# A change to a kernel

A Trainium2 kernel in raw Bass for eight cores. Each change is traced through the code before it is run; then its result is given, and at the end why.

## The inputs

From the reference program:

~~~python
D_MODEL = 1024
BATCH = 16
SEQ = 2048
DEPTH = 2
N_META = 16
HEAD_DIM = 64
N_Q_HEADS = D_MODEL // HEAD_DIM
N_KV_HEADS = N_Q_HEADS // 4
GQA_GROUP = N_Q_HEADS // N_KV_HEADS
WINDOW = 128
BLOCK = 128
POOL_WINDOWS = (2, 4, 8, 16)
N_POOL_GROUPS = len(POOL_WINDOWS)
POOL_GROUP_DIM = D_MODEL // N_POOL_GROUPS
D_FF = ((8 * D_MODEL // 3 + 255) // 256) * 256
N_MIXERS = 2
N_ATTN_LAYERS = (DEPTH + 1) // N_MIXERS
N_POOL_LAYERS = DEPTH // N_MIXERS
QKV_DIM = (N_Q_HEADS + 2 * N_KV_HEADS) * HEAD_DIM
RMS_EPS = 1e-6
NEG_INF = -1e30
kernel_name = 'hybrid_window_gqa_multiscale_pool_macaron'
def setup_inputs(seed: int = 0) -> dict:
    key = jax.random.key(seed)
    ks = jax.random.split(key, 16)
    nrm = jax.random.normal
    f32 = jnp.float32
    return {
        'x': nrm(ks[0], (BATCH, SEQ, D_MODEL), f32),
        'meta_tokens': nrm(ks[1], (N_META, D_MODEL), f32),
        'ffn_norm': 1.0 + 0.02 * nrm(ks[2], (DEPTH, 2, D_MODEL), f32),
        'w_gate_up': nrm(ks[3], (DEPTH, 2, D_MODEL, 2 * D_FF), f32) * D_MODEL ** -0.5,
        'w_down': nrm(ks[4], (DEPTH, 2, D_FF, D_MODEL), f32) * D_FF ** -0.5,
        'mixer_norm': 1.0 + 0.02 * nrm(ks[5], (DEPTH, D_MODEL), f32),
        'w_qkv': nrm(ks[6], (N_ATTN_LAYERS, D_MODEL, QKV_DIM), f32) * D_MODEL ** -0.5,
        'q_norm': 1.0 + 0.02 * nrm(ks[7], (N_ATTN_LAYERS, HEAD_DIM), f32),
        'k_norm': 1.0 + 0.02 * nrm(ks[8], (N_ATTN_LAYERS, HEAD_DIM), f32),
        'sink_logit': nrm(ks[9], (N_ATTN_LAYERS, N_Q_HEADS), f32),
        'w_o': nrm(ks[10], (N_ATTN_LAYERS, N_Q_HEADS * HEAD_DIM, D_MODEL), f32) * (N_Q_HEADS * HEAD_DIM) ** -0.5,
        'w_pool_in': nrm(ks[11], (N_POOL_LAYERS, D_MODEL, D_MODEL), f32) * D_MODEL ** -0.5,
        'w_pool_group': nrm(ks[12], (N_POOL_LAYERS, N_POOL_GROUPS, POOL_GROUP_DIM, POOL_GROUP_DIM), f32) * POOL_GROUP_DIM ** -0.5,
        'pool_scale': 1.0 + 0.02 * nrm(ks[13], (N_POOL_LAYERS, D_MODEL), f32),
        'w_pool_out': nrm(ks[14], (N_POOL_LAYERS, D_MODEL, D_MODEL), f32) * D_MODEL ** -0.5,
    }
~~~

## The kernel

This version passes the check below. Parts that the changes do not touch are left out, as marked.

~~~python
import numpy as np
from contextlib import ExitStack
import concourse.bass as bass
import concourse.mybir as mybir
from concourse.bass_utils import run_bass_kernel_spmd
F32 = mybir.dt.float32
BF16 = mybir.dt.bfloat16
AF = mybir.ActivationFunctionType
ALU = mybir.AluOpType
AX = mybir.AxisListType
D = 1024
SEQ = 2048
NM = 16
L = SEQ + NM
KC = 8
NJ = 22
EPS = 1e-6
# ... lines 18 to 21 left out
    def __init__(self, name, lo=None, hi=None, grp=None, excl=False):
# ... lines 23 to 28 left out
        self.lo = lo
        self.hi = hi
        self.ov = []
class Op:
    __slots__ = ("idx", "eng", "thr", "fn", "dur", "deps", "sem", "inc", "nbytes", "val", "end", "done", "tag")
    def __init__(self, idx, eng, thr, fn, dur, deps, sem, inc, nbytes):
        self.idx = idx
        self.eng = eng
        self.thr = thr
        self.fn = fn
        self.dur = dur
        self.deps = deps
        self.sem = sem
        self.inc = inc
        self.nbytes = nbytes
# ... lines 44 to 50 stand in the diff
    def __init__(self):
        self.ops = []
        self.tag = ""
        self.bufs = []
        self.semkeys = []
    def buf(self, name, lo=None, size=None, grp=None, excl=False):
        b = Buf(name, lo, None if lo is None else lo + size, grp, excl)
        if lo is not None:
            for o in self.bufs:
                if o.lo < b.hi and b.lo < o.hi and (grp is None or o.grp != grp):
                    o.ov.append(b)
                    b.ov.append(o)
            self.bufs.append(b)
        return b
    def _add(self, eng, thr, fn, dur, reads, writes, sem, inc, nbytes, also):
# ... lines 66 to 83 left out
        op = Op(idx, eng, thr, fn, dur, deps, sem, inc, nbytes)
# ... lines 85 to 95 left out
    def op(self, eng, thr, fn, dur, reads=(), writes=(), also=False):
        return self._add(eng, thr, fn, dur, reads, writes, eng, 1, 0, also)
    def dma(self, eng, thr, semkey, items, nbytes, reads=(), writes=()):
        if semkey not in self.semkeys:
            self.semkeys.append(semkey)
        dur = (0.6 if eng == "pool" else 0.06) * len(items)
        return self._add(eng, thr, items, dur, reads, writes, semkey, 16 * len(items), nbytes, False)
# ... lines 103 to 167 left out
    def emit(self, order, block, semobj, last):
        ops = self.ops
        def run(e, h):
            known = {}
            for o in order[e]:
# ... lines 173 to 183 left out
                if o.nbytes:
                    for dst, src in o.fn:
                        h.dma_start(out=dst, in_=src).then_inc(semobj[o.sem], 16)
# ... lines 187 to 194 left out
        def _(h):
            run("pe", h)
        @block.scalar
        def _(h):
            run("act", h)
        @block.vector
        def _(h):
            run("dve", h)
        @block.gpsimd
        def _(h):
# ... lines 205 to 207 left out
def t_dve(n):
    return 0.16 + n / 960.0
def t_act(n):
    return 0.2 + n / 1200.0
KS = 4
JS = [(0, 4), (4, 8), (8, 12), (12, 17), (17, 22)]
U0 = [(0, 400), (400, 384), (784, 256)]
U1 = [(1040, 512), (1552, 512)]
# ... lines 216 to 224 stand in the diff
        return nc.dram_tensor(name, list(shape), F32, kind="ExternalInput").ap()
    xT = din("xT", [2, 128, KC, L])
    wgu = din("wgu", [4, 128, NJ, 2048])
    wd = din("wd", [4, 128, KC, NJ * 128])
    cst_d = din("cst", [128, 208])
# ... lines 230 to 234 left out
    wq_d = din("wq", [128, KC, D])
# ... lines 236 to 244 left out
    R = Rec()
    with ExitStack() as st:
        ent = st.enter_context
        TOT = 220928
        sb = ent(nc.sbuf_tensor("sb", [128, TOT // 4], F32))
        ps = ent(nc.psum_tensor("ps", [128, 8, 512], F32))
        def carve(off, nbytes, dt=F32):
            a = sb[:, off // 4:(off + nbytes) // 4]
            return a.bitcast(BF16) if dt == BF16 else a
# ... lines 254 to 256 left out
            def take(self, nbytes, dt=F32):
                off = self.at
                self.at += (nbytes + 31) // 32 * 32
                assert self.at <= TOT, (self.at, TOT)
                return off, carve(off, nbytes, dt)
        ar = Area(0)
        _, CST = ar.take(832)
        _, IDF = ar.take(512)
        _, IDB = ar.take(256, BF16)
        _, ONE = ar.take(256, BF16)
        gains = CST[:, 0:48].rearrange("p (g k) -> p g k", k=KC)
# ... lines 268 to 273 left out
        nhalf = CST[:, 139:140]
        invc = CST[:, 140:204].rearrange("p (g e) -> p g e", e=16)
        Bc = R.buf("cst")
        BPS = [R.buf("ps%d" % i, excl=True) for i in range(8)]
        XNo, XN = ar.take(KC * 1040 * 2, BF16)
        ACo, AC = ar.take(NJ * 1040 * 2, BF16)
        NW = 5
# ... lines 281 to 297 stand in the diff
        rot = {}
        def nxt(key, n):
            v = rot.get(key, 0)
            rot[key] = (v + 1) % n
            return v
        HB = {}
        def h_new(stage, s, t0, t1):
# ... lines 305 to 307 left out
        def h_bufs(stage, s, t0, t1, m=None):
            if stage < 0:
                return []
            out = []
            got = 0
            for a, b, bufs in HB[(stage, s)]:
                if a < t1 and t0 < b:
                    got += min(b, t1) - max(a, t0)
                    out += bufs if m is None else [bufs[m]]
            assert got == t1 - t0, (stage, s, t0, t1, got)
            return out
        def h_ap(stage, s, t0, t1):
# ... lines 320 to 339 stand in the diff
            blk = [(min(i * m, n - m), m) for i in range(nb)]
            i = nxt("rr", 2)
            ra, bra = RA[i]
            rb, brb = RB[i]
            def mm(h):
                for j, (a, w) in enumerate(blk):
                    for k in range(kc):
                        ins = h.matmul(ps[:w, bk, 508 + j:509 + j], lhsT=Sv[:, k, a:a + w], rhs=ONE[:, 0:1], start=(k == 0), stop=(k == kc - 1))
                return ins
            R.op("pe", thr, mm, 0.09 * nb * kc, reads=[bsq, Bc], writes=[BPS[bk]])
            R.op("dve", thr, lambda h: h.tensor_scalar(out=ra[:m, 0:nb], in0=ps[:m, bk, 508:508 + nb], scalar1=1.0 / D, scalar2=EPS, op0=ALU.mult, op1=ALU.add),
                 0.2, reads=[BPS[bk]], writes=[bra])
            R.op("pool", thr, lambda h: h.tensor_tensor(out=rb[:m, 0:nb], in0=ra[:m, 0:nb], in1=nhalf[:m, :].to_broadcast([m, nb]), op=ALU.pow),
                 0.6 + 0.15 * nb, reads=[bra, Bc], writes=[brb])
            def mt(h):
                for j, (a, w) in enumerate(blk):
                    ins = h.transpose(ps[:, bk, a:a + w], rb[:w, j:j + 1].to_broadcast([w, 128]), IDF[:w, :w])
                return ins
            R.op("pe", thr, mt, 0.25 * nb, reads=[brb, Bc], writes=[BPS[bk]])
        def ffn_unit(s, f, tiles, src, dst):
            t0 = tiles[0][0]
            R.tag = "ffn%d.%d.%d" % (s, f, t0 > 600)
            nt = sum(n for _, n in tiles)
            subs = subtiles(tiles)
            XV = XN[:, 0:KC * nt].rearrange("p (k t) -> p k t", k=KC)
            AV = AC[:, 0:NJ * nt].rearrange("p (j t) -> p j t", j=NJ)
            kx = ("x", nt)
            if kx not in XNB:
                XNB[kx] = [R.buf("xn", XNo, KC * 1040 * 2, "xn%d" % nt) for _ in subs]
                ACB[kx] = [[R.buf("ac", ACo + 2 * (j * nt + a - t0), 2 * n, "ac%d" % nt) for a, n in tiles] for j in range(NJ)]
# ... lines 370 to 387 stand in the diff
                        t_dve(n), reads=[bhn, BPS[nb], Bc], writes=[bx[i]], also=k > 0)
            def xbufs(a, n):
                return [bx[i] for i, (c, m) in enumerate(subs) if c < a + n and a < c + m]
            for j in range(NJ):
                w = nxt("w", NW)
                Wv = Wt[w][1][:, 0:2048].rearrange("p (g k c) -> p g k c", g=2, k=KC)
                R.dma("pool", "W", "w%d" % w, [(Wt[w][1][:, 0:2048], wgu[f, :, j, :])], 128 * 2048 * 4, reads=[H1[1][1]] if first and j == 1 else [H1[4][1]] if first and j == 2 else [], writes=[BW[w]])
                for ti, (a, n) in enumerate(tiles):
                    pg = nxt("gu", 2)
                    for g in range(2):
                        for k0 in range(0, KC, KS):
                            def mm(h, g=g, pg=pg, a=a, n=n, Wv=Wv, k0=k0):
                                for k in range(k0, k0 + KS):
                                    ins = h.matmul(ps[:, 2 * pg + g, :n], lhsT=Wv[:, g, k, :], rhs=XV[:, k, a - t0:a - t0 + n], start=(k == 0), stop=(k == KC - 1))
                                return ins
                            R.op("pe", "F", mm, t_pe(*[n] * KS), reads=[BW[w]] + xbufs(a, n), writes=[BPS[2 * pg + g]])
                    t = nxt("t", NT)
                    T = Tt[t][1]
                    R.op("act", "F", lambda h, pg=pg, n=n, T=T: h.activation(out=T[:, :n], in_=ps[:, 2 * pg, :n], func=AF.Tanh, scale=0.5),
                         t_act(n), reads=[BPS[2 * pg]], writes=[BT[t]])
                    R.op("dve", "F", lambda h, pg=pg, n=n, T=T: h.scalar_tensor_tensor(out=T[:, :n], in0=T[:, :n], scalar=1.0, in1=ps[:, 2 * pg, :n], op0=ALU.add, op1=ALU.mult),
                         t_dve(n), reads=[BT[t], BPS[2 * pg]], writes=[BT[t]])
                    R.op("dve", "F", lambda h, pg=pg, n=n, T=T, j=j, a=a: h.tensor_tensor(out=AV[:, j, a - t0:a - t0 + n], in0=T[:, :n], in1=ps[:, 2 * pg + 1, :n], op=ALU.mult),
                         t_dve(n), reads=[BT[t], BPS[2 * pg + 1]], writes=[ACB[kx][j][ti]])
            hb = h_new(dst, s, t0, t0 + nt)
            for m in range(KC):
                w = nxt("w", NW)
                Wv = Wt[w][1][:, 0:2816].rearrange("p (j c) -> p j c", j=NJ)
                R.dma("pool", "W", "w%d" % w, [(Wt[w][1][:, 0:2816], wd[f, :, m, :])], 128 * 2816 * 4, writes=[BW[w]])
                r = nxt("r", NR)
                Rv = Rt[r][1][:, 0:nt]
                R.dma("sp", "R", "rl%d" % r, [(Rv, h_ap(src, s, t0, t0 + nt)[:, m, :])], 128 * nt * 4, reads=h_bufs(src, s, t0, t0 + nt, m), writes=[BR[r]])
                for ti, (a, n) in enumerate(tiles):
                    bk = nxt("dn", 3)
                    for j0, j1 in JS:
                        def mm(h, j0=j0, j1=j1, bk=bk, a=a, n=n, Wv=Wv):
                            for j in range(j0, j1):
                                ins = h.matmul(ps[:, bk, :n], lhsT=Wv[:, j, :], rhs=AV[:, j, a - t0:a - t0 + n], start=(j == 0), stop=(j == NJ - 1))
                            return ins
                        R.op("pe", "F", mm, t_pe(*[n] * (j1 - j0)), reads=[BW[w]] + [ACB[kx][j][ti] for j in range(j0, j1)], writes=[BPS[bk]])
                    R.op("dve", "F", lambda h, bk=bk, a=a, n=n, Rv=Rv: h.scalar_tensor_tensor(
# ... lines 429 to 437 stand in the diff
            return a, R.buf(name, off, nbytes)
        Ko, Kt = am.take(2 * L * 2, BF16)
        Kt = Kt.rearrange("p (r t) -> p r t", r=2)
        Vo, Vt = am.take(17 * 512, BF16)
        Vt = Vt.rearrange("p (b r x d) -> p b r x d", b=17, r=2, x=2)
# ... lines 443 to 445 left out
        QKV0 = am.at
        BK = [R.buf("K%d" % b, Ko, 4 * L, "K") for b in range(17)]
        BV = [R.buf("V%d" % b, Vo, 17 * 512, "V") for b in range(17)]
        aq = Area(QKV0)
        WQ, BWQ = mtake(aq, "wq", 16384, BF16)
        WQ = WQ.rearrange("p (k c) -> p k c", k=KC)
        WKV, BWKV = mtake(aq, "wkv", 8192, BF16)
# ... lines 453 to 460 stand in the diff
        KN = [mtake(aq, "kn%d" % i, 1024) for i in range(2)]
        QS = [mtake(aq, "qs%d" % i, 2048, BF16) for i in range(2)]
        CX = [mtake(aq, "cx%d" % i, 128) for i in range(2)]
        CY = [mtake(aq, "cy%d" % i, 128) for i in range(2)]
        at = Area(QKV0)
        WO, BWO = mtake(at, "wo", 16384, BF16)
        WO = WO.rearrange("p (k c) -> p k c", k=KC)
# ... lines 468 to 470 left out
        BMM, Bbmm = mtake(at, "bmm", 64)
        NB0, Bnb0 = mtake(at, "nb0", 64)
        QT = [mtake(at, "qt%d" % i, 2048, BF16) for i in range(2)]
        TM = [mtake(at, "tm%d" % i, 6144) for i in range(2)]
        TMM, BTMM = mtake(at, "tmm", 2048)
        PT = [mtake(at, "pt%d" % i, 3072, BF16) for i in range(4)]
        PM = [mtake(at, "pm%d" % i, 1024, BF16) for i in range(2)]
# ... lines 478 to 484 stand in the diff
            R.tag = "qkv%d" % s
            R.dma("pool", "MW", "mwq", [(WQ, wq_d)], 128 * 8192 * 4, reads=[XNB[("x", 1040)][4]] if first else [], writes=[BWQ])
            R.dma("pool", "MW", "mwkv", [(WKV, wkv_d)], 128 * 4096 * 4, writes=[BWKV])
            if first:
                R.op("dve", "M", lambda h: h.memset(Km, 0.0), 0.3, writes=[BKm])
                R.op("dve", "M", lambda h: h.memset(Vm, 0.0), 0.3, writes=[BVm])
            blocks = [(0, 16)] + [(16 + 128 * i, 128) for i in range(16)]
            def qkv(b):
                ks, nk = blocks[b]
                i = b % 2
                hq, bhq = HQ[i]
                Hb = hq[:, 0:KC * nk].rearrange("p (k t) -> p k t", k=KC)
# ... lines 497 to 518 stand in the diff
                            ins = h.matmul(ps[:nk, bk, :], lhsT=xv[:, k, :], rhs=W_[:, k, c0:c0 + 512], start=(k == 0), stop=(k == KC - 1))
                        return ins
                    R.op("pe", "M", mm, t_pe(*[512] * 8), reads=[bxq, bw], writes=[BPS[bk]])
                    R.op("act", "M", lambda h, bk=bk, r0=r0: h.activation(out=raw[:nk, r0:r0 + 512], in_=ps[:nk, bk, :], func=AF.Copy),
                         t_act(512), reads=[BPS[bk]], writes=[braw], also=bk < 6)
                yield
# ... lines 525 to 534 stand in the diff
                kn, bkn = KN[i]
                qn, bqn = QN[i]
# ... lines 537 to 544 stand in the diff
                qs, bqs = QS[i]
                qv = qs[:, 0:8 * nk]
                def mk(h):
                    for r in range(2):
                        ins = h.transpose(ps[:, 6, 128 * r:128 * r + nk], kn[:nk, 128 * r:128 * r + 128], IDF[:nk, :nk])
                    return ins
                R.op("pe", "M", mk, 0.6, reads=[bkn, Bc], writes=[BPS[6]])
                tb = ps[:, 7, :].bitcast(BF16)
                def mq(h):
                    for c in range(8):
                        ins = h.transpose(tb[:, 128 * c:128 * c + nk], qn[:nk, 128 * c:128 * c + 128], IDB[:nk, :nk])
# ... lines 556 to 563 left out
                if b == 0:
                    for r in range(2):
                        for x in range(2):
                            lo = 64 * x
# ... lines 568 to 629 left out
                    def mm(h, bks=bks, kks=kks, nk=nk):
                        for x in range(2):
                            ins = h.matmul(ps[:nk, bks[x], :W], lhsT=Kt[64 * x:64 * x + 64, p, kks:kks + nk], rhs=qv[64 * x:64 * x + 64, p * W:p * W + W], start=True, stop=True)
                        return ins
# ... lines 634 to 662 left out
                    def mm(h, r=r, kb=kb, last=last):
                        for bk in (6, 7):
                            for x in range(2):
                                kv = 2 * p + x
                                if r == 0:
                                    w = (Vm if bk == 6 else ONE[:, 0:64])[32 * kv:32 * kv + 32, :]
                                    ins = h.matmul(ps[64 * x:64 * x + 64, bk, :W], lhsT=w, rhs=pm[32 * kv:32 * kv + 32, :W], start=True, stop=False,
                                                   tile_position=(32 * kv, 64 * x))
                                else:
                                    nk = blocks[kb][1]
                                    w = Vt[:nk, kb, p, x, :] if bk == 6 else ONE[:nk, 0:64]
                                    pt = PT[o["pt"][x]][0]
                                    ins = h.matmul(ps[64 * x:64 * x + 64, bk, :W], lhsT=w, rhs=pt[:nk, (r - 1) * 512:(r - 1) * 512 + W], start=False, stop=last,
                                                   tile_position=(0, 64 * x))
                        return ins
# ... lines 678 to 691 left out
            def fin(o, ri):
                b, nq, p = o["b"], o["nq"], o["p"]
                W = 4 * nq
                rd, brd = RD[ri]
                g0 = 0 if b == 0 else (b - 1) // 2 * 256 + 16
                ng = 16 if b == 0 else 256
# ... lines 698 to 701 left out
                R.op("dve", "M", lambda h: h.tensor_tensor(
                    out=ov[:, 4 * p:4 * p + 4, a0:a0 + nq], in0=od[:, :W].rearrange("p (g a) -> p g a", g=4), in1=rd[:, :W].rearrange("p (g a) -> p g a", g=4), op=ALU.mult),
                    t_dve(W), reads=[bod, brd], writes=[BOT], also=not first_o)
                if p == 1 and b % 2 == 0:
                    oproj(g0, ng, ov)
# ... lines 707 to 713 stand in the diff
                    def mm(h, m=m, bk=bk):
                        for c in range(8):
                            ins = h.matmul(ps[:, bk, :ng], lhsT=WO[:, c, 128 * m:128 * m + 128], rhs=ov[:, c, :], start=(c == 0), stop=(c == 7))
                        return ins
# ... lines 718 to 724 stand in the diff
            for qb, p in work:
                cur = scores(qb, p, prev)
                if fins is not None:
                    fin(*fins)
                fins = None
# ... lines 730 to 737 left out
        ap_ = Area(MIX)
        WI, BWI = mtake(ap_, "wi", 16384, BF16)
        WI = WI.rearrange("p (k c) -> p k c", k=KC)
        WP, BWP = mtake(ap_, "wp", 16384, BF16)
        WP = WP.rearrange("p (k c) -> p k c", k=KC)
# ... lines 743 to 755 stand in the diff
        WT, BWT = mtake(aw, "wt", 16384, BF16)
        WT = WT.rearrange("p (k c) -> p k c", k=KC)
        WG, BWG = mtake(aw, "wg", 4096, BF16)
        WG = WG.rearrange("p (k c) -> p k c", k=KC)
        SC, BSC = mtake(aw, "sc", 4096)
        def poolmix(s):
            src, dst = 3, 4
# ... lines 763 to 767 left out
            for m in range(KC):
                for gg in range(2):
                    bk = 4 + nxt("p", 4)
                    def mm(h, m=m, gg=gg, bk=bk):
                        for g2 in range(2):
                            g = 2 * gg + g2
                            for kk in range(2):
                                ins = h.matmul(ps[:, bk, 256 * g2:256 * g2 + 256], lhsT=WT[:, 2 * g + kk, 128 * m:128 * m + 128], rhs=WG[:, 2 * g + kk, :],
                                               start=(kk == 0), stop=(kk == 1))
                        return ins
# ... lines 778 to 802 stand in the diff
                    hw = 1 << g
                    ui = ch % 2
                    U, bu = UU[ui]
                    bk = 4 + nxt("p", 4)
                    def mm(h, ch=ch, bk=bk, n=n, Xv=Xv):
                        for k in range(KC):
                            ins = h.matmul(ps[:, bk, :n], lhsT=WI[:, k, 128 * ch:128 * ch + 128], rhs=Xv[:, k, :], start=(k == 0), stop=(k == KC - 1))
                        return ins
# ... lines 811 to 818 left out
                    cur, bcur = U, bu
# ... lines 820 to 822 left out
                    while w_ <= hw:
                        T, bt = TT[lv % 2]
                        ln -= w_
                        R.op("dve", "M", lambda h, cur=cur, T=T, w_=w_, ln=ln: h.tensor_tensor(out=T[:, 0:ln], in0=cur[:, 0:ln], in1=cur[:, w_:w_ + ln], op=ALU.add),
                             t_dve(ln), reads=[bcur], writes=[bt])
                        cur, bcur = T, bt
                        w_ *= 2
# ... lines 830 to 836 stand in the diff
                        R.op("dve", "M", lambda h, U=U, ch=ch, hw=hw, Pv=Pv: h.tensor_tensor(out=Pv[:, ch, 0:hw], in0=PS_[:, 0:hw], in1=U[:, 8:8 + hw], op=ALU.subtract),
                             0.15, reads=[BPSM, bu], writes=[BPL[ch]])
                    if o1 == L and hw > 1:
                        nr = hw - 1
                        tb = no - nr
                        R.op("dve", "M", lambda h, cur=cur, g=g, hw=hw, nr=nr, tb=tb: h.tensor_tensor(out=PS_[:, 0:nr], in0=cur[:, 8 + tb - hw:8 + tb - hw + nr], in1=invc[:, g, 8:8 + nr], op=ALU.mult),
# ... lines 843 to 846 left out
                for m in range(KC):
                    ri = nxt("pr", 6)
                    rv, brv = PR[ri]
                    R.dma("sp", "ML", "pr%d" % ri, [(rv[:, 0:no], h_ap(src, s, o0, o1)[:, m, :])], 128 * no * 4, reads=h_bufs(src, s, o0, o1, m), writes=[brv])
                    bk = 4 + nxt("p", 4)
                    def mm(h, m=m, bk=bk, no=no, Pv=Pv):
                        for c in range(8):
                            ins = h.matmul(ps[:, bk, :no], lhsT=WP[:, c, 128 * m:128 * m + 128], rhs=Pv[:, c, :], start=(c == 0), stop=(c == 7))
                        return ins
# ... lines 856 to 862 stand in the diff
            for tiles in ((U0L if f == 3 else U0), U1):
                ffn_unit(s, f, tiles, src, dst)
        ffn(0, 0)
        ffn(1, 0)
# ... lines 867 to 880 left out
        sems = {k: ent(nc.semaphore("s_" + k)) for k in ["pe", "act", "dve", "pool", "sp"]}
# ... lines 882 to 967 left out
    for core in range(8):
# ... lines 969 to 977 left out
    res = run_bass_kernel_spmd(nc, in_maps, core_ids=list(range(8)))
    out = np.empty((16, SEQ, D), f)
    for core in range(8):
# ... lines 981 to 983 left out
~~~

## The check

Each version is built for the chip and then run in the instruction-level simulator with its race detector on. The run must end, and the outputs must be finite and agree with the reference within bounds. A version can fail by a data race, a semaphore race, a deadlock, NaN or inf, wrong values, a read of memory that it has not written, or a refusal by the build. The simulator fills memory that was never written with NaN and refuses most reads of bytes that still belong to an earlier tile. The race detector takes semaphore waits and drains, with what follows from them, as order. Queue order serves between TensorE's matmuls and transposes, except in the row-tile case below; on another engine it does not order a compute instruction's write after an earlier compute instruction's read, whatever the distance. It also counts as data races, when nothing orders them, two engines on one PSUM bank and 32-partition quadrant, reads included; two matmuls from different row tiles of one tiling mode into one bank and quadrant; and two Pool instructions in which different Q7 cores both read or both write the same 16 partitions, the cores being counted from each operand's start partition. A wait on an engine's compute instruction covers its earlier compute instructions. Most reads of SBUF or PSUM bytes last written under another tensor's name are refused, padding included.

## Change 1, to the kernel above

~~~diff
--- before.py
+++ after.py
@@ -44,7 +44,7 @@
         self.val = None
         self.end = None
         self.done = False
-PRIO = {"C": 0, "MW": 1, "MQ": 1, "ML": 1, "MS": 2, "M": 3, "N": 4, "NL": 5, "R": 6, "S": 7, "W": 8, "F": 9}
+PRIO = {"C": 0, "Q": 5, "MW": 1, "MQ": 1, "MT": 4, "ML": 1, "MS": 2, "M": 3, "N": 4, "NL": 5, "R": 6, "S": 7, "W": 8, "F": 9}
 SEMLAT = 0.15
 LEAD = {("dve", "F"): 0.3, ("act", "F"): 0.3}
 class Rec:
@@ -216,9 +216,11 @@
 U0L = [(16, 512), (528, 512)]
 def subtiles(tiles):
     t0 = tiles[0][0]
-    n = sum(x for _, x in tiles)
-    s = 208 if n == 1040 else 256
-    return [(t0 + i, s) for i in range(0, n, s)]
+    if t0 == 0:
+        return [(0, 144), (144, 256), (400, 256), (656, 256), (912, 128)]
+    return [(t0 + i, 256) for i in range(0, 1024, 256)]
+def blocks_of(t0, t1):
+    return [(b, a, n) for b, a, n in [(0, 0, 16)] + [(i + 1, 16 + 128 * i, 128) for i in range(16)] if t0 <= a < t1]
 def build_program(ffns=4):
     nc = bass.Bass("TRN2", target_bir_lowering=False, dynamic_dma_scratch_size=8192)
     def din(name, shape):
@@ -281,17 +283,24 @@
         Wt = [ar.take(5632, BF16) for _ in range(NW)]
         NR = 3
         Rt = [ar.take(4160) for _ in range(NR)]
-        HNs = [(ar.take(8192)[1], R.buf("hn")) for _ in range(2)]
+        HN = (ar.take(8192)[1], R.buf("hn"))
         NT = 2
         Tt = [ar.take(2048) for _ in range(NT)]
         SQo, SQ = ar.take(4096, BF16)
-        _, SA = ar.take(2048)
+        FA = (ar.take(4160)[1], R.buf("fa"))
+        FS = [(ar.take(2080, BF16)[1], R.buf("fs")) for _ in range(2)]
+        MC, RC, BRC = {}, {}, {}
+        for k in range(5):
+            for s_ in range(2):
+                x = ar.take(136)[1]
+                MC[(k, s_)], RC[(k, s_)] = x[:, 0:17], x[:, 17:34]
+                BRC[(k, s_)] = [R.buf("rc") for _ in range(17)]
         RA = [(ar.take(32)[1], R.buf("ra")) for _ in range(2)]
         RB = [(ar.take(32)[1], R.buf("rb")) for _ in range(2)]
         BW = [R.buf("w%d" % i) for i in range(NW)]
         BR = [R.buf("r%d" % i) for i in range(NR)]
         BT = [R.buf("t%d" % i) for i in range(NT)]
-        BSQ, BSA = R.buf("sq"), R.buf("sa")
+        BSQ = R.buf("sq")
         XNB = {}
         ACB = {}
         MIX = ar.at
@@ -320,20 +329,61 @@
             return xT[s, :, :, t0:t1] if stage < 0 else hd[stage][s][:, :, t0:t1]
         H1 = [(carve(MIX + 12288 * i, 8192), R.buf("h1_%d" % i, MIX + 12288 * i, 8192)) for i in range(5)]
         S1 = [(carve(MIX + 12288 * i + 8192, 4096, BF16), R.buf("s1_%d" % i, MIX + 12288 * i + 8192, 4096)) for i in range(5)]
-        H1[0] = HNs[1]
+        H1[0] = HN
         for i in range(5):
-            Hv = H1[i][0][:, 0:KC * 208].rearrange("p (k t) -> p k t", k=KC)
-            R.dma("sp", "C", "h1_%d" % i, [(Hv, xT[0, :, :, 208 * i:208 * i + 208])], 128 * KC * 208 * 4, writes=[H1[i][1]])
+            a, n = subtiles(U0)[i]
+            Hv = H1[i][0][:, 0:KC * n].rearrange("p (k t) -> p k t", k=KC)
+            R.dma("sp", "C", "h1_%d" % i, [(Hv, xT[0, :, :, a:a + n])], 128 * KC * n * 4, writes=[H1[i][1]])
             if i == 0:
                 R.dma("sp", "C", "cst", [(CST, cst_d), (IDF, idn_d)], 150000, writes=[Bc])
         R.op("dve", "C", lambda h: h.memset(ONE, 1.0), 0.2, writes=[Bc], also=True)
         R.op("act", "C", lambda h: h.activation(out=SQ[:, 0:8], in_=ONE[:, 0:8], func=AF.Tanh), 1.5, reads=[Bc], writes=[BSQ])
         R.op("dve", "C", lambda h: h.tensor_copy(out=IDB, in_=IDF), 0.2, reads=[Bc], writes=[Bc])
-        def add_chunks(Sv, n, thr, bsq, sa, bsa):
-            av = sa[:, 0:2 * n].rearrange("p (k t) -> p k t", k=2)
-            for o, x, y, rd, wr, m in ((av, Sv[:, 0:2, :], Sv[:, 2:4, :], [bsq], bsa, 2 * n), (av, av, Sv[:, 4:6, :], [bsq, bsa], bsa, 2 * n),
-                                       (av, av, Sv[:, 6:8, :], [bsq, bsa], bsa, 2 * n), (Sv[:, 0, :], av[:, 0, :], av[:, 1, :], [bsa], bsq, n)):
-                R.op("pool", thr, lambda h, o=o, x=x, y=y: h.tensor_tensor(out=o, in0=x, in1=y, op=ALU.add), 0.3 + m * 0.0019, reads=rd, writes=[wr])
+        def stats(key, t0, t1, acc, bacc, bk, thr):
+            bl = blocks_of(t0, t1)
+            mc, rc, brc = MC[key], RC[key], [BRC[key][b] for b, _, _ in bl]
+            def mm(h):
+                for i, (b, a, n) in enumerate(bl):
+                    ins = h.matmul(ps[:n, bk, 500 + i:501 + i], lhsT=acc[:, a - t0:a - t0 + n], rhs=ONE[:, 0:1], start=True, stop=True)
+                return ins
+            R.op("pe", thr, mm, 0.07 * len(bl) + 0.1, reads=[bacc, Bc], writes=[BPS[bk]])
+            for i0, i1 in ([(0, 1)] if bl[0][2] == 16 else []) + [(sum(x[2] == 16 for x in bl), len(bl))]:
+                if i0 < i1:
+                    n, b = bl[i0][2], bl[i0][0]
+                    R.op("dve", thr, lambda h, i0=i0, i1=i1, n=n, b=b: h.tensor_scalar(
+                        out=mc[:n, b:b + i1 - i0], in0=ps[:n, bk, 500 + i0:500 + i1], scalar1=1.0 / D, scalar2=EPS, op0=ALU.mult, op1=ALU.add),
+                        0.2, reads=[BPS[bk]], writes=brc[i0:i1])
+                    R.op("pool", thr, lambda h, i0=i0, i1=i1, n=n, b=b: h.tensor_tensor(
+                        out=rc[:n, b:b + i1 - i0], in0=mc[:n, b:b + i1 - i0], in1=nhalf[:n, :].to_broadcast([n, i1 - i0]), op=ALU.pow),
+                        0.6 + 0.17 * (i1 - i0), reads=brc[i0:i1] + [Bc], writes=brc[i0:i1])
+        def square_add(m, src, bsrc, n, acc, ring, name, thr):
+            a_, ba = acc
+            if m == 0:
+                R.op("act", thr, lambda h: h.activation(out=a_[:, :n], in_=src, func=AF.Square), t_act(n), reads=[bsrc], writes=[ba])
+                return None
+            q_, bq = ring[nxt(name, 2)]
+            R.op("act", thr, lambda h: h.activation(out=q_[:, :n], in_=src, func=AF.Square), t_act(n), reads=[bsrc], writes=[bq])
+            o_, bo = (a_, ba) if m < KC - 1 else (q_, bq)
+            R.op("pool", thr, lambda h: h.tensor_tensor(out=o_[:, :n], in0=a_[:, :n], in1=q_[:, :n], op=ALU.add), 0.25 + 0.00145 * n, reads=[ba, bq], writes=[bo])
+            return q_, bq
+        def rows(key, t0, t1, bk, thr):
+            rc = RC[key]
+            todo = []
+            at = 0
+            for b, a, n in blocks_of(0, L):
+                if a < t1 and t0 < a + n:
+                    lo = max(0, t0 - a) // 32 * 32
+                    hi = min(n, t1 - a)
+                    todo.append((b, lo, hi, at))
+                    if not at:
+                        skip = t0 - (a + lo)
+                    at += hi - lo
+            def mt(h):
+                for b, lo, hi, at in todo:
+                    ins = h.transpose(ps[:, bk, at:at + hi - lo], rc[lo:hi, b:b + 1].to_broadcast([hi - lo, 128]), IDF[lo:hi, lo:hi])
+                return ins
+            R.op("pe", thr, mt, 0.22 * len(todo), reads=[BRC[key][x[0]] for x in todo] + [Bc], writes=[BPS[bk]])
+            return skip
         def rms_rows(Sv, n, bk, thr, bsq, kc=1):
             nb = -(-n // 128)
             m = -(-n // nb)
@@ -370,18 +420,18 @@
             bx = XNB[kx]
             first = (s, f, t0) == (0, 0, 0)
             for i, (a, n) in enumerate(subs):
-                hi = i if first else nxt("hn", 2)
-                (hn, bhn), (sq, bsq), nb = (HNs[hi], (SQ, BSQ), 3) if not first else (H1[i], S1[i], 3 + 4 * (i % 2))
+                (hn, bhn), (sq, bsq), nb = (HN, (SQ, BSQ), 3) if not first else (H1[i], S1[i], 3 + 4 * (i % 2))
                 Hv = hn[:, 0:KC * n].rearrange("p (k t) -> p k t", k=KC)
                 Sv = sq[:, 0:KC * n].rearrange("p (k t) -> p k t", k=KC)
                 if not first:
-                    R.dma("sp", "NL", "hn%d" % hi, [(Hv, h_ap(src, s, a, a + n))], 128 * KC * n * 4, reads=h_bufs(src, s, a, a + n), writes=[bhn])
-                for q in range(2):
-                    R.op("act", "N", lambda h, Hv=Hv, Sv=Sv, q=q: h.activation(out=Sv[:, 4 * q:4 * q + 4, :], in_=Hv[:, 4 * q:4 * q + 4, :], func=AF.Square),
-                         t_act(4 * n), reads=[bhn], writes=[bsq], also=q > 0)
-                if not first:
-                    add_chunks(Sv, n, "N", bsq, SA, BSA)
-                rms_rows(Sv, n, nb, "N", bsq, KC if first else 1)
+                    R.dma("sp", "NL", "hn", [(Hv, h_ap(src, s, a, a + n))], 128 * KC * n * 4, reads=h_bufs(src, s, a, a + n), writes=[bhn])
+                if src < 0:
+                    for q in range(2):
+                        R.op("act", "N", lambda h, Hv=Hv, Sv=Sv, q=q: h.activation(out=Sv[:, 4 * q:4 * q + 4, :], in_=Hv[:, 4 * q:4 * q + 4, :], func=AF.Square),
+                             t_act(4 * n), reads=[bhn], writes=[bsq], also=q > 0)
+                    rms_rows(Sv, n, nb, "N", bsq, KC)
+                else:
+                    rows((src, s), a, a + n, nb, "N")
                 for k in range(KC):
                     R.op("dve", "N", lambda h, k=k, a=a, n=n, Hv=Hv, nb=nb: h.scalar_tensor_tensor(
                         out=XV[:, k, a - t0:a - t0 + n], in0=Hv[:, k, :], scalar=gains[:, f, k:k + 1], in1=ps[:, nb, :n], op0=ALU.mult, op1=ALU.mult),
@@ -429,9 +479,13 @@
                         out=Rv[:, a - t0:a - t0 + n], in0=ps[:, bk, :n], scalar=0.25, in1=Rv[:, a - t0:a - t0 + n], op0=ALU.mult, op1=ALU.add),
                         t_dve(n), reads=[BPS[bk], BR[r]], writes=[BR[r]], also=ti > 0)
                 if dst < 5:
+                    acc = square_add(m, Rv, BR[r], nt, FA, FS, "fs", "Q")
+                if dst < 5:
                     R.dma("sp", "S", "rs%d" % r, [(hd[dst][s][:, m, t0:t0 + nt], Rv)], 128 * nt * 4, reads=[BR[r]], writes=[hb[m]])
                 else:
                     R.dma("sp", "S", "rs%d" % r, [(outT[s, :, m, t0 - NM:t0 - NM + nt], Rv)], 128 * nt * 4, reads=[BR[r]], writes=[hb[m]])
+            if dst < 5:
+                stats((dst, s), t0, t0 + nt, *acc, 3, "Q")
         am = Area(MIX)
         def mtake(area, name, nbytes, dt=F32):
             off, a = area.take(nbytes, dt)
@@ -453,8 +507,6 @@
         WKV = WKV.rearrange("p (k c) -> p k c", k=KC)
         HQ = [mtake(aq, "hq%d" % i, KC * 128 * 4) for i in range(2)]
         RAW = [mtake(aq, "raw%d" % i, 6144) for i in range(2)]
-        QA, BQA = mtake(aq, "qa", 1024)
-        SB = [mtake(aq, "sb%d" % i, 2048, BF16) for i in range(2)]
         XQ = [mtake(aq, "xq%d" % i, 2048, BF16) for i in range(2)]
         SF, BSF = mtake(aq, "sf", 2560, BF16)
         QN = [mtake(aq, "qn%d" % i, 2048, BF16) for i in range(2)]
@@ -478,7 +530,9 @@
         RD = [mtake(at, "rd%d" % i, 2048) for i in range(2)]
         OD = [mtake(at, "od%d" % i, 2048) for i in range(2)]
         OT, BOT = mtake(at, "ot", 8 * 256 * 2, BF16)
-        RS = [mtake(at, "res%d" % i, 1024) for i in range(8)]
+        RS = [mtake(at, "res%d" % i, 1024) for i in range(6)]
+        OA = mtake(at, "oa", 1024)
+        OS = [mtake(at, "os%d" % i, 512, BF16) for i in range(2)]
         BQD = [[R.buf("qd") for _ in range(17)] for _ in range(2)]
         def attention(s, first):
             src, dst = 0, 1
@@ -497,22 +551,15 @@
                 R.dma("sp", "ML", "hq%d" % i, [(Hb, h_ap(src, s, ks, ks + nk))], 128 * KC * nk * 4, reads=h_bufs(src, s, ks, ks + nk), writes=[bhq])
                 yield
                 raw, braw = RAW[i]
-                sb_, bsb = SB[i]
-                sv = sb_[:, 0:KC * nk].rearrange("p (k t) -> p k t", k=KC)
                 xq_, bxq = XQ[i]
                 xv = xq_[:, 0:KC * nk].rearrange("p (k t) -> p k t", k=KC)
-                R.op("act", "M", lambda h: h.activation(out=sv, in_=Hb, func=AF.Square), t_act(8 * nk), reads=[bhq], writes=[bsb])
                 R.op("dve", "M", lambda h: h.tensor_tensor(out=xv, in0=Hb, in1=gains[:, 4, :].rearrange("p (k o) -> p k o", o=1).to_broadcast([128, KC, nk]), op=ALU.mult),
                      t_dve(8 * nk), reads=[bhq, Bc], writes=[bxq])
-                add_chunks(sv, nk, "M", bsb, QA, BQA)
                 yield
-                R.op("pe", "M", lambda h: h.matmul(ps[:nk, 7, 0:1], lhsT=sv[:, 0, :], rhs=ONE[:, 0:1], start=True, stop=True), 0.1, reads=[bsb, Bc], writes=[BPS[7]])
                 cx, bcx = CX[i]
                 cy, bcy = CY[i]
-                R.op("dve", "M", lambda h: h.tensor_scalar(out=cx[:nk, 20:21], in0=ps[:nk, 7, 0:1], scalar1=1.0 / D, scalar2=EPS, op0=ALU.mult, op1=ALU.add),
-                     0.2, reads=[BPS[7]], writes=[bcx])
-                R.op("dve", "M", lambda h: h.tensor_scalar(out=cx[:nk, 21:22], in0=cx[:nk, 20:21], scalar1=64.0 * EPS, scalar2=None, op0=ALU.mult),
-                     0.2, reads=[bcx], writes=[bcx])
+                R.op("dve", "M", lambda h: h.tensor_scalar(out=cx[:nk, 20:21], in0=MC[(src, s)][:nk, b:b + 1], scalar1=64.0 * EPS, scalar2=None, op0=ALU.mult),
+                     0.2, reads=[BRC[(src, s)][b]], writes=[bcx])
                 for bk, W_, bw, c0, r0 in ((6, WKV, BWKV, 0, 1024), (4, WQ, BWQ, 0, 0), (5, WQ, BWQ, 512, 512)):
                     def mm(h, bk=bk, W_=W_, c0=c0):
                         for k in range(KC):
@@ -525,10 +572,10 @@
                 R.op("act", "M", lambda h: h.activation(out=SF[:nk, :], in_=raw[:nk, 0:1280], func=AF.Square), t_act(1280), reads=[braw], writes=[BSF])
                 R.op("dve", "M", lambda h: h.tensor_reduce(out=cx[:nk, 0:20], in_=SF[:nk, :].rearrange("p (h d) -> p h d", d=64), axis=AX.X, op=ALU.add),
                      t_dve(1280), reads=[BSF, bcx], writes=[bcx])
-                R.op("dve", "M", lambda h: h.tensor_scalar(out=cx[:nk, 0:20], in0=cx[:nk, 0:20], scalar1=cx[:nk, 21:22], scalar2=None, op0=ALU.add),
+                R.op("dve", "M", lambda h: h.tensor_scalar(out=cx[:nk, 0:20], in0=cx[:nk, 0:20], scalar1=cx[:nk, 20:21], scalar2=None, op0=ALU.add),
                      0.2, reads=[bcx], writes=[bcx])
-                R.op("pool", "M", lambda h: h.tensor_tensor(out=cy[:nk, 0:21], in0=cx[:nk, 0:21], in1=nhalf[:nk, :].to_broadcast([nk, 21]), op=ALU.pow),
-                     3.7, reads=[bcx, Bc], writes=[bcy])
+                R.op("pool", "M", lambda h: h.tensor_tensor(out=cy[:nk, 0:20], in0=cx[:nk, 0:20], in1=nhalf[:nk, :].to_broadcast([nk, 20]), op=ALU.pow),
+                     4.4, reads=[bcx, Bc], writes=[bcy])
                 yield
                 R.op("dve", "M", lambda h: h.tensor_tensor(out=cy[:nk, 0:20], in0=cy[:nk, 0:20], in1=cvec[:nk, :], op=ALU.mult),
                      0.2, reads=[bcy, Bc], writes=[bcy])
@@ -537,8 +584,8 @@
                 R.op("dve", "M", lambda h: h.tensor_tensor(out=kn[:nk, :].rearrange("p (h d) -> p h d", d=64), in0=raw[:nk, 1024:1280].rearrange("p (h d) -> p h d", d=64),
                                                            in1=cy[:nk, 16:20].rearrange("p (h o) -> p h o", o=1).to_broadcast([nk, 4, 64]), op=ALU.mult),
                      t_dve(256), reads=[braw, bcy], writes=[bkn])
-                R.op("act", "M", lambda h: h.activation(out=Vt[:nk, b, :, :, :].rearrange("p r x d -> p (r x d)"), in_=raw[:nk, 1280:1536], func=AF.Identity, scale=cy[:nk, 20:21]),
-                     t_act(256) + 0.1, reads=[braw, bcy], writes=[BV[b]])
+                R.op("act", "M", lambda h: h.activation(out=Vt[:nk, b, :, :, :].rearrange("p r x d -> p (r x d)"), in_=raw[:nk, 1280:1536], func=AF.Identity, scale=RC[(src, s)][:nk, b:b + 1]),
+                     t_act(256) + 0.1, reads=[braw, BRC[(src, s)][b]], writes=[BV[b]])
                 R.op("dve", "M", lambda h: h.tensor_tensor(out=qn[:nk, :].rearrange("p (h d) -> p h d", d=64), in0=raw[:nk, 0:1024].rearrange("p (h d) -> p h d", d=64),
                                                            in1=cy[:nk, 0:16].rearrange("p (h o) -> p h o", o=1).to_broadcast([nk, 16, 64]), op=ALU.mult),
                      t_dve(1024), reads=[braw, bcy], writes=[bqn])
@@ -707,7 +754,7 @@
             def oproj(g0, ng, ov):
                 hb = h_new(dst, s, g0, g0 + ng)
                 for m in range(KC):
-                    ri = nxt("res", 8)
+                    ri = nxt("res", 6)
                     rv, brv = RS[ri]
                     R.dma("sp", "ML", "res%d" % ri, [(rv[:, 0:ng], h_ap(src, s, g0, g0 + ng)[:, m, :])], 128 * ng * 4, reads=h_bufs(src, s, g0, g0 + ng, m), writes=[brv])
                     bk = 4 + nxt("s", 2)
@@ -718,7 +765,9 @@
                     R.op("pe", "M", mm, t_pe(*[ng] * 8), reads=[BWO, BOT], writes=[BPS[bk]])
                     R.op("dve", "M", lambda h, bk=bk, rv=rv: h.tensor_tensor(out=rv[:, 0:ng], in0=ps[:, bk, :ng], in1=rv[:, 0:ng], op=ALU.add),
                          t_dve(ng), reads=[BPS[bk], brv], writes=[brv])
+                    acc = square_add(m, rv[:, 0:ng], brv, ng, OA, OS, "os", "MT")
                     R.dma("sp", "MS", "ress%d" % ri, [(hd[dst][s][:, m, g0:g0 + ng], rv[:, 0:ng])], 128 * ng * 4, reads=[brv], writes=[hb[m]])
+                stats((dst, s), g0, g0 + ng, *acc, 4 + nxt("s", 2), "MT")
             work = [(qb, p) for qb in range(-1, 16) for p in range(2)]
             prev = None
             fins = None
@@ -743,13 +792,13 @@
         tmpo = ap_.at
         HP, BHP = mtake(ap_, "hp", KC * 430 * 4)
         XP, BXP = mtake(ap_, "xp", KC * 430 * 2, BF16)
-        SP_, BSP = mtake(ap_, "sp", KC * 430 * 2, BF16)
         PLo, PL = ap_.take(KC * 414 * 2, BF16)
         BPL = [R.buf("pl%d" % i, PLo, KC * 414 * 2, "PL") for i in range(KC)]
         UU = [mtake(ap_, "u%d" % i, 1792) for i in range(2)]
         TT = [mtake(ap_, "tt%d" % i, 1792) for i in range(2)]
         PR = [mtake(ap_, "pr%d" % i, 1664) for i in range(6)]
-        PA, BPA = mtake(ap_, "pa", 3456)
+        PA = mtake(ap_, "pa", 1600)
+        PQ = [mtake(ap_, "pq%d" % i, 800, BF16) for i in range(2)]
         PS_, BPSM = mtake(ap_, "psm", 128)
         print(ap_.at, at.at, aq.at)
         aw = Area(tmpo)
@@ -778,25 +827,20 @@
                     R.op("pe", "M", mm, t_pe(*[256] * 4), reads=[BWT, BWG], writes=[BPS[bk]])
                     R.op("dve", "M", lambda h, m=m, gg=gg, bk=bk: h.tensor_tensor(out=WI[:, m, 512 * gg:512 * gg + 512], in0=ps[:, bk, :], in1=SC[:, 512 * gg:512 * gg + 512], op=ALU.mult),
                          t_dve(512), reads=[BPS[bk], BSC], writes=[BWI], also=m + gg > 0)
-            outs = [(0, 413), (413, 826), (826, 1239), (1239, 1652), (1652, 2064)]
+            outs = [(0, 272), (272, 656), (656, 1040), (1040, 1424), (1424, 1808), (1808, 2064)]
             for o0, o1 in outs:
                 no = o1 - o0
                 i0, i1 = max(0, o0 - 8), min(L, o1 + 8)
                 n = i1 - i0
                 Hv = HP[:, 0:KC * n].rearrange("p (k t) -> p k t", k=KC)
-                Sv = SP_[:, 0:KC * n].rearrange("p (k t) -> p k t", k=KC)
                 Xv = XP[:, 0:KC * n].rearrange("p (k t) -> p k t", k=KC)
                 Pv = PL[:, 0:KC * no].rearrange("p (k t) -> p k t", k=KC)
                 R.dma("sp", "ML", "hp", [(Hv, h_ap(src, s, i0, i1))], 128 * KC * n * 4, reads=h_bufs(src, s, i0, i1), writes=[BHP])
-                for q in range(4):
-                    R.op("act", "M", lambda h, q=q, Hv=Hv, Sv=Sv: h.activation(out=Sv[:, 2 * q:2 * q + 2, :], in_=Hv[:, 2 * q:2 * q + 2, :], func=AF.Square),
-                         t_act(2 * n), reads=[BHP], writes=[BSP], also=q > 0)
                 bk = 4 + nxt("p", 4)
-                add_chunks(Sv, n, "M", BSP, PA, BPA)
-                rms_rows(Sv, n, bk, "M", BSP)
+                sk = rows((src, s), i0, i1, bk, "M")
                 for k in range(KC):
-                    R.op("dve", "M", lambda h, k=k, n=n, Hv=Hv, Xv=Xv, bk=bk: h.scalar_tensor_tensor(
-                        out=Xv[:, k, :], in0=Hv[:, k, :], scalar=gains[:, 5, k:k + 1], in1=ps[:, bk, :n], op0=ALU.mult, op1=ALU.mult),
+                    R.op("dve", "M", lambda h, k=k, n=n, Hv=Hv, Xv=Xv, bk=bk, sk=sk: h.scalar_tensor_tensor(
+                        out=Xv[:, k, :], in0=Hv[:, k, :], scalar=gains[:, 5, k:k + 1], in1=ps[:, bk, sk:sk + n], op0=ALU.mult, op1=ALU.mult),
                         t_dve(n), reads=[BHP, BPS[bk], Bc], writes=[BXP], also=k > 0)
                 for ch in range(KC):
                     g = ch // 2
@@ -830,7 +874,7 @@
                         lv += 1
                     R.op("dve", "M", lambda h, cur=cur, U=U, ch=ch, hw=hw, no=no, Pv=Pv: h.scalar_tensor_tensor(
                         out=Pv[:, ch, :], in0=cur[:, 8 - hw:8 - hw + no], scalar=0.5 / hw, in1=U[:, 8:8 + no], op0=ALU.mult, op1=ALU.subtract),
-                        t_dve(no), reads=[bcur, bu, BSP], writes=[BPL[ch]])
+                        t_dve(no), reads=[bcur, bu], writes=[BPL[ch]])
                     if o0 == 0:
                         R.op("dve", "M", lambda h, cur=cur, g=g, hw=hw: h.tensor_tensor(out=PS_[:, 0:hw], in0=cur[:, 8 - hw:8], in1=invc[:, g, 0:hw], op=ALU.mult),
                              0.15, reads=[bcur, Bc], writes=[BPSM])
@@ -856,7 +900,9 @@
                     R.op("pe", "M", mm, t_pe(*[no] * 8), reads=[BWP] + BPL, writes=[BPS[bk]])
                     R.op("dve", "M", lambda h, bk=bk, rv=rv, no=no: h.tensor_tensor(out=rv[:, 0:no], in0=ps[:, bk, :no], in1=rv[:, 0:no], op=ALU.add),
                          t_dve(no), reads=[BPS[bk], brv], writes=[brv])
+                    acc = square_add(m, rv[:, 0:no], brv, no, PA, PQ, "pq", "MT")
                     R.dma("sp", "MS", "prs%d" % ri, [(hd[dst][s][:, m, o0:o1], rv[:, 0:no])], 128 * no * 4, reads=[brv], writes=[hb[m]])
+                stats((dst, s), o0, o1, *acc, 4 + nxt("p", 4), "MT")
         def ffn(s, f):
             src = (-1, 1, 2, 4)[f]
             dst = (0, 2, 3, 5)[f]
~~~

### Trace

1. Hunks in order.
 - PRIO gains threads Q and MT.
 - `subtiles` becomes 144/256/256/256/128 for t0=0 and four of 256 otherwise; `blocks_of` is new.
 - Areas: one `HN`; SA goes; `FA`, `FS` and ten `MC`/`RC` pairs with `BRC` arrive.
 - The `H1` preload follows the new sizes.
 - `add_chunks` gives way to `stats`, `square_add`, `rows`.
 - ffn_unit: statistics are computed only for src<0; otherwise `rows` into bank nb. The down loop gains `square_add`, then `stats` on bank 3.
 - qkv: QA, SB and its own statistic go; MC feeds cx[20], RC scales V.
 - oproj: ring of 8 becomes 6, OA/OS added, `stats` on bank 4 or 5.
 - poolmix: SP_ goes, PA shrinks, PQ added, new `outs`, `rows` with skip `sk`, `stats`.

2. Does the space still fit? Main area: minus 8192 minus 2048, plus 4160, plus 2*2080, plus 10*160 (136 rounds to 160). That is -10240 + 9920 = -320 bytes. The `at` area: -2*1024 + 1024 + 2*512 = 0. Pool area: -6880 - 3456 + 1600 + 1600. Nothing grows.

3. Sizes of the new operands. FA holds 1040 fp32, FS 1040 bf16, and nt is at most 1040. OA and OS hold 256, ng is at most 256. PA holds 400 fp32 and PQ 400 bf16; the largest `no` is 384. HP and XP have 430 columns; the largest n is 664-264=400. HN holds 2048 fp32 = 8*256. All fit.

4. First unit. Tiles n=144, 256, 256, 256, 128 go through `rms_rows`: n=144 gives nb=2, m=72, blk (0,72),(72,72); 128 gives one block. The five H1 slots match five subtiles, and `XNB[("x", 1040)][4]` still exists. H1[0] is HN under the same Buf, so unit (0,1)'s "hn" load is ordered after the first unit's DVE reads by `writes=[bhn]`. The semaphore "hn" has one DMA in flight, since the next load must wait for the readers of the last.

5. `square_add`, trips m=0, 1, 7. m=0: ACT writes a_ in fp32. m=1: ACT writes ring 0, Pool does a_ = a_ + q_. m=7: `o_, bo = (a_, ba) if m < KC - 1 else (q_, bq)` puts the sum into the bf16 ring slot, which is returned. Can a later ACT write of a_ pass the Pool reads? The Pool op lists `reads=[ba, bq]` and the m=0 op lists `writes=[ba]`, so the recorder sees the pair. Rv's square reads BR[r]; the next "rl" load writes BR[r]. All operands are SBUF, so Pool is legal. The bf16 rounding of 128 positive partials costs well under a percent.

6. `stats`. For (0,1040): blocks b=0..8 (a=912 is b=8), columns 500..508 of bank 3. For (1040,2064): b=9..16, columns 500..507. lhsT is bf16 and rhs ONE is bf16. Block 0 writes 16 partitions; the split `[(0, 1)]` then (1,9) reads `ps[:16, ...]` alone and 128 partitions for the others, so no unwritten PSUM is read. oproj's ng=16 gives (0,1) and the empty (1,1), skipped by `if i0 < i1`. ng=256 from 16 gives b=1,2. Pool's outs start at 0, 272, 656, 1040, 1424, 1808; each after 0 is 16+128k, so every block lies whole in one piece. Each start=True write is its own group, so clearing bits harms nothing.

7. Who writes each MC/RC column before its read? Stages 0, 2, 3 come from ffn, 1 from oproj, 4 from pool. Keys cover k=0..4 and both s. Stage 5 is skipped by `if dst < 5`. Readers name BRC, last written by Pool, whose own wait covers the DVE write. Pool's 16-row and 128-row instructions both start at partition 0, so core assignment matches.

8. qkv. Removed: the bank-7 matmul and its DVE read. cx[20] is now MC*64*EPS, added to the 20 head sums through `cx[:nk, 20:21]`; this is the old cx[21]. Pool raises only 0:20. V uses RC, the old cy[20]. No printed line still reads cy[20].

9. `rows` in the FFN. Subtiles all start on block boundaries (0, 144, ..., 912; 1040+256i; 16+256i for U0L), so lo=0 and skip=0. Unused skip is harmless.

10. `rows` in poolmix. i0=0, i1=280: K=16, 128, 128, 8; skip 0. i0=264, i1=664: block 2 has 264-144=120, lo=96, K=32, skip=264-240=24; then three of 128, then block 6 with hi=8. Total 32+384+8=424 columns; `ps[:, bk, sk:sk+n]` reads 24..424. Last: i0=1800, block at 1680, lo=96, 32+128+128=288, read 24..288. The columns are right, and both rc and IDF start at partition 96, a legal row tile in the Trainium skill's tiling rules.

11. Is there a row-tile conflict in step 10? Within one `mt`, K=32 at row 96 and K=8 at row 0 are two 32-row tiles writing all quadrants of one bank with no semaphore between. Three K=128 transposes stand between them, using every row group and so a different tiling mode. Queue order serves from the row-96 tile to a full-array transpose, and from that to the row-0 tile; the pair is ordered through them. The PV code has the same kind of mode change: row 32*kv with K=32, then K=128 at tile (0,64x), one bank. It is the riskiest spot: a purely pairwise rule would report a race here.

12. Bank rotation. oproj's extra `nxt("s", 2)` changes the parity of banks 4/5, so scores' row tiles 0 and 64 may swap banks. Each new write lists BPS, so the earlier evacuation stands between. The middle score lines are left out; the printed one indexes `bks[x]`.

13. The dropped BSP read on the PL write guarded no PL bytes. PL's layout changes between no=272 and 384, but each `m` matmul lists all of `BPL`, so a write to any BPL[ch] follows every reader. `h_bufs` coverage stays exact over 0..2064.

14. Nothing in steps 2 to 13 ends in a failure. The riskiest access is the row-96 and row-0 transposes into one bank, closed by the full-array transposes that `todo` places between them. Second is the hidden scheduler's handling of the new threads, for which PRIO has entries. A pass is expected, with a data race as the alternative.

Verdict before the run: it passes the check (chance of passing: 68 in 100).

### Result

The version failed with a data race.

~~~text
PsumBankConflict: PSUM bank conflict (core 0): PE WRITE(ps) and the earlier PE WRITE(ps) both use PSUM bank 6, partitions 0-31, and nothing orders them: the earlier instruction is PE instruction #14183 and engine PE is only synchronized with PE instructions through #14166. PSUM collision: two Tensor Engine matmuls from different row tiles (stationary operands at SBUF partitions 96 and 0, tiling mode 32x128) write the same PSUM bank quadrant (partitions 0-127 and 0-127) without ordering. The PE array runs different row tiles of one tiling mode concurrently; on trn2 this is NRT error 1004 (PSUM_COLLISION) at 4 or more fp32 columns per matmul and silently wrong sums at 1-2 columns.
Prior Instruction I-18471 :  PE Matmult out=[dt.float32@ps_set+3072:[[4096, 128], [1, 32]]] in=[dt.float32@sb_set+5302576:[[55232, 32], [1, 32]], dt.float32@sb_set+5334931:[[55232, 32], [0, 128]]] start_tensor_calc=True stop_tensor_calc=True is_transpose=True tile_size=(32, 128) tile_position=(96, 0) 
Current Instruction I-18475 :  PE Matmult out=[dt.float32@ps_set+3488:[[4096, 128], [1, 8]]] in=[dt.float32@sb_set+208:[[55232, 8], [1, 8]], dt.float32@sb_set+32663:[[55232, 8], [0, 128]]] start_tensor_calc=True stop_tensor_calc=True is_transpose=True tile_size=(32, 128) tile_position=(0, 0)  update:S[s_pe]++1
~~~

## Trying a fix

Step 11 named this pair and wrongly cleared it through the K=128 transposes. Bank 6 starts at 3072; 3488 is column 416 = 32+384, the tail with `hi`=8. Queue order cannot join row tiles 96 and 0. A tail above 64 rows leaves 32x128 mode; 72 makes 488 columns.

~~~diff
--- before.py
+++ after.py
@@ -374,5 +374,5 @@
                 if a < t1 and t0 < a + n:
                     lo = max(0, t0 - a) // 32 * 32
-                    hi = min(n, t1 - a)
+                    hi = min(n, max(t1 - a, 72))
                     todo.append((b, lo, hi, at))
                     if not at:
~~~

The tail becomes a full-array transpose at row 0, so only one 32-row tile remains per bank use; the 32-row to full-array step drew no report. The widest call takes 32+384+72=488 columns, under 512, and `sk` is unchanged. Rows 8 to 71 of the tail's `rc` column are written and covered by its BRC read; FFN calls end on block boundaries and keep their sizes. A later fault hidden by this one is the main risk. Chance of passing: 86 in 100.

The patched version passed the check.

The pass confirms that the row-96 and row-0 pair was the fault; the patched version was not run on a chip. This is a cure: each call of `rows` now holds at most one 32-row tile. It gives up 64 more unused PSUM columns at the tail of five of the six poolmix pieces. The first piece did not need them, since its K=16 and K=8 transposes share row tile 0. No other printed place needs mending.

## Why change 1 failed

The check's rule decides: queue order does not order different row tiles of one mode in one bank and quadrant, and full-array instructions between them supply no wait. The Trainium skill's PSUM page also leaves row tiles to software. Before the change, `rms_rows` transposed only from partition 0.

Chip harm is unclear: the skill measured writes from two different row tiles of one mode colliding, but it also says that matmuls start and complete in program order, and here three full-array transposes stand between the two.

The trace in hindsight. Step 11 went wrong. It found the exact pair, then closed it with "the pair is ordered through them". That ordering through K=128 transposes was assumed; the check excepts row tiles from queue order without mentioning intervening instructions. The step even named the pairwise reading and set it aside.

Its PV precedent does not fit. There the output slices `ps[64 * x:64 * x + 64, bk, :W]`, which `tile_position=(32 * kv, 64 * x)` matches, put the two K=32 row tiles' writes on partitions from 64x, so different quadrants, and the later `tile_position=(0, 64 * x)` matmuls have K=`nk`, which is 128 for every block but block 0 (the lines that choose `kb` are left out), and K=128 is another mode.

Step 10's columns were right, but it listed one middle piece; 656, 1040 and 1424 have the same lo=96 start and 8-row end. The patched version keeps that start and lengthens the end. Step 14 inherits the error. The space sums in step 2 recount correctly.

To carry over. When a change slices the contraction rows of several matmuls or transposes into one PSUM bank, list each one's start partition and tiling mode, and treat two different row tiles of one mode in one quadrant as unordered, even with full-array matmuls between, unless a semaphore wait or a drain orders them.
